# A change to a kernel

A Trainium2 kernel in raw Bass. Each change is traced through the code before it is run; then its result is given, and at the end why.

## The inputs

From the reference program:

~~~python
D_MODEL = 1024
BATCH = 1
SEQ = 256
DEPTH = 2
N_MIXERS = 2
N_HEADS = 8
HEAD_DIM = D_MODEL // N_HEADS
ATTN_WIDTH = N_HEADS * HEAD_DIM
BLOCK = 256
TOPK_BLOCKS = 3
QUERY_CHUNK = 32
CONV_WIDTH = 3
D_FF = int(math.ceil((8 * D_MODEL / 3) / 256) * 256)
N_ATTN_LAYERS = (DEPTH + 1) // 2
N_CONV_LAYERS = DEPTH // 2
EPS = 1e-6
N_A_LAYERS = DEPTH // 2
N_B_LAYERS = DEPTH - N_A_LAYERS
MIX_W = D_MODEL
MEM_LEN = 256
MEM_HEADS = 4
MEM_HEAD_DIM = 64
MEM_W = MEM_HEADS * MEM_HEAD_DIM
SEQ_MIX_W = MIX_W - MEM_W
HGRN_EXPAND = 128
HGRN_HEADS = SEQ_MIX_W // HGRN_EXPAND
HGRN_DK = HGRN_EXPAND
HGRN_DV = SEQ_MIX_W // HGRN_HEADS
HGRN_CHUNK = 64
SB_HEAD_DIM = 64
SB_HEADS = SEQ_MIX_W // SB_HEAD_DIM
SB_BLOCK = 128
A_IN_W = 4 * SEQ_MIX_W + MEM_W
B_IN_W = SEQ_MIX_W + MEM_W
N_GROUPS = 4
EXPERTS_PER_GROUP = 4
N_EXPERTS = N_GROUPS * EXPERTS_PER_GROUP
TOP_K_IN_GROUP = 2
D_EXPERT = 256
DEEPNORM_ALPHA = (2 * DEPTH) ** 0.25
DEEPNORM_BETA = (8 * DEPTH) ** -0.25
def setup_inputs(seed=0):
    out = dict(first_inputs(seed))
    for name, value in second_inputs(seed + 1).items():
        if name != "x":
            out[name + "_2"] = value
    return out
def setup_inputs(seed=0):
    import zlib
    import numpy as np
    out = dict(_drawn_inputs(seed))
    spreads = {}
    factors = {'norm_mix': 3.464,
     'norm_ffn': 4.515,
     'q_gain': 8.0,
     'k_gain': 8.0,
     'mem_2': 3.461,
     'a_gnorm_2': 8.0,
     'w_mem_kv_2': 2.999,
     'b_group_2': 8.0,
     'b_router_2': 8.0}
    for name, (base, spread) in spreads.items():
        noise = np.random.default_rng([zlib.crc32(name.encode()), seed]).standard_normal(out[name].shape)
        drawn = base * np.exp(spread * noise) if base else spread * noise
        out[name] = __import__('jax').numpy.asarray(drawn.astype(out[name].dtype))
    for name, factor in factors.items():
        out[name] = (out[name] * factor).astype(out[name].dtype)
    return out
~~~

## The kernel

This version passes the check below. Parts that the changes do not touch are left out, as marked.

~~~python
import math
from contextlib import ExitStack, contextmanager
import concourse.bass as bass
from concourse import mybir
F32 = mybir.dt.float32
F32R = mybir.dt.float32r
U8 = mybir.dt.uint8
I32 = mybir.dt.int32
ALU = mybir.AluOpType
ACT = mybir.ActivationFunctionType
AX = mybir.AxisListType
P = 128
S = 256
TT = S // P
D = 1024
KT = D // P
NC = 512
UK = 4
RAW = 6
SPL = 3
DEPTH = 2
# ... lines 22 to 25 left out
NEXP = 16
GRP = 4
OVER = GRP - 1
NTILE = NEXP + OVER
# ... lines 30 to 32 left out
EPS = 1e-6
LN_EPS = 1e-5
ALPHA = (2 * DEPTH) ** 0.25
SLOT0 = 1024.0
class Count:
    def __init__(self, sem):
        self.sem, self.n, self.per, self.it = sem, 0, 0, None
    def value(self, ahead=0):
        return self.n + ahead if self.it is None else self.it * self.per + (self.n + ahead)
    def up(self, by=1):
        self.n += by
        return self.value()
# ... lines 45 to 73 left out
def build(nc, A, out):
    ctx = ExitStack()
    with ctx:
        def sb(name, shape, dt=F32):
            return ctx.enter_context(nc.sbuf_tensor(name, shape, dt))
        def sem(name):
            return ctx.enter_context(nc.semaphore(name))
        raw = [sb(f"raw{i}", [P, UK, NC]) for i in range(RAW)]
        wh = [sb(f"w_high{i}", [P, UK, NC], F32R) for i in range(SPL)]
        wl = [sb(f"w_low{i}", [P, UK, NC], F32R) for i in range(SPL)]
        xs = sb("x_rows", [P, TT, D])
# ... lines 85 to 88 left out
        mem_h, mem_l = (nc.alloc_sbuf_tensor_at(name, [P, KT, S], F32R, offset=features_at + i * KT * S * 4)
# ... lines 90 to 93 left out
        W = sb("scratch", [P, 41 * 256])
# ... lines 95 to 109 left out
        st = sb("stats", [P, 65])
# ... lines 111 to 130 left out
        lnv = W[:, 0:8 * 256].rearrange("p (g n) -> p g n", g=2)
# ... lines 132 to 150 left out
        ps = ctx.enter_context(nc.psum_tensor("ps", [P, 8, 512], F32))
# ... lines 152 to 158 left out
        row_loaded = sem("row_loaded")
# ... lines 160 to 165 left out
        h_split = sem("h_split")
        l_split = sem("l_split")
        unit_used = sem("unit_used")
        act_step = sem("act_step")
        dve_step = sem("dve_step")
# ... lines 171 to 177 left out
        root_ready = sem("root_ready")
        stat_ready = sem("stat_ready")
        x0_ready = sem("x0_ready")
        row0_ready = sem("row0_ready")
# ... lines 182 to 191 left out
        x_ready = sem("x_ready")
# ... lines 193 to 243 left out
        sel_turns = sem("sel_turns")
        turns_taken = sem("turns_taken")
        turn_high = sem("turn_high")
        y_high = sem("y_high")
        y_low = sem("y_low")
        y_half = sem("y_half")
        scaled0 = sem("scaled0")
        scattered = sem("scattered")
        scores_cleared = sem("scores_cleared")
# ... lines 253 to 258 stand in the diff
        used_until = PLAN["end"]
        first_rows = [cring[:, 0, :, :].rearrange("p k n -> p (k n)"), cring[:, 1, :, :].rearrange("p k n -> p (k n)"),
                      W[:, 16 * 256:24 * 256], W[:, 24 * 256:32 * 256], Z[:, :], FT[:, 8:16, :].rearrange("p k t -> p (k t)"),
                      FT[:, 0:8, :].rearrange("p k t -> p (k t)"), cring[:, 1, :, :].rearrange("p k n -> p (k n)")]
        silu_wide = W[:, 32 * 256:33 * 256].rearrange("p (k m) -> p k m", k=KT)
        mod_rows = FT[:, 0:2, :].rearrange("p a t -> p (a t)")
        levels_in = FT[:, 16:20, :].rearrange("p a t -> p (a t)")
        def layer0_acc(c):
            return accw[:, c - 4 if c < 6 else c - 2, :]
        def mod(which):
# ... lines 269 to 277 left out
        def moba_wave(w):
# ... lines 279 to 284 left out
            return dict(heads=heads, w=3 * P, spans=((0, P), (P, 3 * P)), turns=((0, 0), (P, P), (2 * P, 2 * P)),
                        blk=2 * w, nb=2, rows=P, turned=[two_rows(x) for x in (W[:, 20 * 256:24 * 256], W[:, 16 * 256:20 * 256], spare, W[:, 20 * 256:24 * 256])],
                        prob=[two_rows(spare), tv[:, :, NC:2 * NC], two_rows(Z[:, 0:1024]), two_rows(Z[:, 1024:2048])][w])
        def mem_wave(l, w):
            heads = []
            for a in range(2):
                r = slice(64 * a, 64 * a + 64)
# ... lines 292 to 296 left out
            places = [W[:, o * 256:o * 256 + 1024].rearrange("p (a c) -> p a c", a=2) for o in (16, 20)] if l else \
                [FT[:, 12:16, :].rearrange("p (a k) t -> p a (k t)", a=2), tv[:, :, 0:NC]]
# ... lines 299 to 351 left out
        def _(sp):
            xr = A["x"].rearrange("b (t p) d -> p (b t) d", p=P)
            wa = A["w_ada"][0].rearrange("(k p) n -> p k n", p=P)
            def first_ada(k):
                sp.dma_start(first_rows[k], wa[:, k, 0:4 * NC]).then_inc(ada_first[k], 16)
# ... lines 357 to 359 left out
            sp.dma_start(xs[:, :, :], xr).then_inc(x_loaded, 16)
# ... lines 361 to 364 left out
            hsp, lsp = Count(h_split), Count(l_split)
            n = [0]
            def load(src_a, src_b, dst_a, dst_b, j=0):
                u = n[0] + j
                slot = u % RAW
                if u >= RAW or hsp.it is not None:
                    sp.wait_ge(h_split, hsp.up())
                    sp.wait_ge(l_split, lsp.up())
                sp.dma_start(dst_a(raw[slot]), src_a).then_inc(raw_loaded[slot], 16)
                sp.dma_start(dst_b(raw[slot]), src_b).then_inc(raw_loaded[slot], 16)
# ... lines 375 to 490 left out
            xrd = Count(x_ready)
# ... lines 492 to 497 left out
        def _(pool):
            used = Count(ada_used)
# ... lines 500 to 519 left out
            xrd = Count(x_ready)
# ... lines 521 to 550 left out
            def apply_rows(turns):
                pool.wait_ge(x_ready, xrd.up())
                pool.wait_ge(xt_ready, 4 * turns - 4)
                first = {7: 1, 9: GRP + 1}
# ... lines 555 to 583 left out
        def _(act):
            step = Count(act_step)
            hsp, used = Count(h_split), Count(unit_used)
# ... lines 587 to 589 left out
            def split(j=0, waited=False):
                u = n[0] + j
                if u >= LIMIT:
                    return
                w = widths.get(u, NC)
                loaded = 32 * (u // RAW + 1)
                act.wait_ge(raw_loaded[u % RAW], loaded if hsp.it is None else hsp.it * 32 + loaded)
                if u >= SPL and not waited:
                    act.wait_ge(unit_used, used.up())
                act.activation(wh[u % SPL][:, :, 0:w], raw[u % RAW][:, :, 0:w], ACT.Copy).then_inc(h_split, 1)
                hsp.up()
# ... lines 601 to 605 left out
            rtr, xrd, x0r = Count(root_ready), Count(x_ready), Count(x0_ready)
            evac = Count(lin_evac)
            eps_col = {EPS: st[:, 60:61], LN_EPS: st[:, 61:62]}
            stat = Count(stat_ready)
# ... lines 610 to 612 left out
            def root_table():
                act.activation(st[:, 63:64], st[:, 60:61], ACT.Sqrt).then_inc(act_step, 1)
                act.wait_ge(act_step, step.up())
            sc0 = Count(scaled0)
            def ln_stats():
                root_table()
                act.wait_ge(stat_ready, stat.up())
                act.activation(st[:, 2:3], st[:, 57:58], ACT.Sqrt, bias=eps_col[LN_EPS]).then_inc(root_ready, 1)
                act.wait_ge(root_ready, rtr.up())
            def ln_rest(scale0=True):
                if scale0:
                    act.wait_ge(stat_ready, stat.up())
                    act.activation(xs[:, 0, :], xs[:, 0, :], ACT.Identity, bias=st[:, 6:7], scale=st[:, 4:5]).then_inc(scaled0, 1)
                    act.wait_ge(scaled0, sc0.up())
                act.wait_ge(stat_ready, stat.up())
                act.activation(st[:, 3:4], st[:, 59:60], ACT.Sqrt, bias=eps_col[LN_EPS]).then_inc(root_ready, 1)
                act.wait_ge(root_ready, rtr.up())
# ... lines 630 to 637 left out
            def rms_quarters():
                for a in range(2):
                    for t in range(TT):
                        c = slice(a * NC, (a + 1) * NC)
                        last = a == t == 1
# ... lines 643 to 736 left out
            def exps(waves, banks, w):
                act.wait_ge(nmax_ready, nmx.up())
                for a in range(2):
                    for t, (c0, c1) in enumerate(waves[w]["spans"]):
                        c = 4 * (w % 2) + 2 * a + t
                        i = act.activation(waves[w]["prob"][:, a, c0:c1], score_banks(w, banks)[:, a, c0:c1], ACT.Exp,
                                           bias=st[:, 8 + c:9 + c], accum_out=st[:, 16 + c:17 + c])
# ... lines 744 to 999 left out
            def root_logs(a):
                act.wait_ge(sq_sum, sqs.up())
                act.activation(two_heads(kd, a), ps[:, a, :].rearrange("p (b t) -> p b t", t=S), ACT.Ln, bias=eps_col[EPS],
                               scale=1.0 / P).then_inc(act_step, 1)
# ... lines 1004 to 1032 left out
            def moe(ph, scale, shift):
# ... lines 1034 to 1075 left out
                def over_in():
                    act.wait_ge(over_gathered, ovg.up())
                    for k in range(KT):
                        i = act.activation(in_windows[:, GRP, k, :], ps[:, 4 + k // 4, (k % 4) * P:(k % 4 + 1) * P], ACT.Identity,
                                           bias=shift[:, k:k + 1], scale=scale[:, k:k + 1])
# ... lines 1081 to 1089 left out
                def y_out(w):
                    act.wait_ge(unit_used, PLAN[ph] + 3 * (GRP * w + GRP - 1) + 5)
# ... lines 1092 to 1125 left out
                act.wait_ge(unit_used, PLAN[ph] + 3 * NTILE)
# ... lines 1127 to 1132 left out
            act.wait_ge(x_ready, xrd.up())
# ... lines 1134 to 1136 left out
            act.wait_ge(unit_used, PLAN["mem1"] + 2)
            mem_out_of(1)
            def kv_done(c):
                act.wait_ge(unit_used, PLAN["kv"] + 2 * c + 2)
            zr, lr, lar, ar = Count(s_ready), Count(l_ready), Count(la_ready), Count(a_ready)
            zr.n = len(MOBA) + len(MEM[0]) + len(MEM[1])
            def sb_abs(w):
                act.wait_ge(s_ready, zr.up())
                act.activation(sb_buf(w), sb_scores(w), ACT.Abs).then_inc(act_step, 1)
                act.wait_ge(act_step, step.up())
            def sb_exp(w):
                act.activation(sb_buf(w), sb_buf(w), ACT.Exp, scale=-1.0).then_inc(act_step, 1)
                act.wait_ge(act_step, step.up())
            def sb_log(w):
                act.activation(sb_buf(w), sb_buf(w), ACT.Ln, bias=1.0).then_inc(l_ready, 1)
# ... lines 1152 to 1157 left out
            features(18, 2, ACT.Copy, last=False, scale=64 ** -0.5)
# ... lines 1159 to 1171 left out
            features(0, 4, ACT.Copy, scale=64 ** -0.5)
# ... lines 1173 to 1178 left out
            features(4, 2, ACT.Copy, last=False, scale=64 ** -0.5)
# ... lines 1180 to 1196 left out
                    act.wait_ge(a_ready, ar.up())
                if i >= 3:
                    head_out(sb_out(i - 3), hh[:, i - 3, :])
                if i == 5:
                    act.activation(hh[:, HG:HG + 2, :], FT[:, 18:20, :], ACT.Copy).then_inc(hh_ready, 1)
                    hhr.up()
                if i == 6:
                    ahead(PLAN["wo2"])
            ahead(PLAN["wo2"] + 2)
            router_high()
# ... lines 1207 to 1214 stand in the diff
            hsp, lsp = Count(h_split), Count(l_split)
            n = [0]
            LIMIT = PLAN["end"]
            widths = narrow_units()
            def split(j=0):
                u = n[0] + j
                if u >= LIMIT:
                    return
                w = widths.get(u, NC)
                dve.wait_ge(h_split, hsp.up())
                dve.tensor_tensor(wl[u % SPL][:, :, 0:w], raw[u % RAW][:, :, 0:w],
                                             wh[u % SPL][:, :, 0:w].bitcast(F32), ALU.subtract).then_inc(l_split, 1)
                lsp.up()
            def ahead(upto):
                while n[0] < upto + SPL:
                    split()
                    n[0] += 1
            rtr, xrd, x0r = Count(root_ready), Count(x_ready), Count(x0_ready)
# ... lines 1233 to 1237 left out
            dve.memset(st[:, 61:62], LN_EPS).then_inc(dve_step, 1)
# ... lines 1239 to 1265 left out
            dve.tensor_scalar(scol[:, :], scol[:, :], 1.0, None, ALU.add).then_inc(dve_step, 1)
            dve.wait_ge(dve_step, step.up())
            dve.reciprocal(scol[:, :], scol[:, :]).then_inc(dve_step, 1)
# ... lines 1269 to 1290 left out
            def mod_cols(layer, which, bank):
# ... lines 1292 to 1296 left out
                dve.tensor_tensor(modB[:, o], m[:, 0:8], b[:, 0:8], ALU.add).then_inc(dve_step, 1)
                dve.wait_ge(dve_step, step.up())
                dve.tensor_tensor(modA[:, o], m[:, 8:16], b[:, 8:16], ALU.add).then_inc(dve_step, 1)
                dve.wait_ge(dve_step, step.up())
                dve.scalar_tensor_tensor(modA[:, o], modA[:, o], 1.0, gain, ALU.add, ALU.mult).then_inc(mod_taken, 1)
                dve.wait_ge(mod_taken, mtk.up())
            def mod_gate(g, bank):
                dve.wait_ge(mod_sums, msum.up())
                dve.tensor_tensor(gb[:, g, :], ps[:, bank:bank + 2, :].rearrange("p a b -> p (a b)"), gb[:, g, :], ALU.add).then_inc(mod_taken, 1)
                dve.wait_ge(mod_taken, mtk.up())
            def rms_apply():
                dve.wait_ge(root_ready, rtr.up())
                dve.reciprocal(st[:, 4:6], st[:, 2:4]).then_inc(dve_step, 1)
                dve.wait_ge(dve_step, step.up())
                dve.tensor_scalar(tv[:, 0, :], xs[:, 0, :], st[:, 4:5], None, ALU.mult).then_inc(dve_step, 1)
                dve.wait_ge(dve_step, step.up())
                dve.tensor_scalar(tv[:, 1, :], xs[:, 1, :], st[:, 5:6], None, ALU.mult).then_inc(xn_ready, 1)
                dve.wait_ge(xn_ready, xn.up())
            def rms_halves(between=None):
                for t in range(TT):
                    dve.wait_ge(root_ready, rtr.up())
                    dve.reciprocal(st[:, 4 + t:5 + t], st[:, 2 + t:3 + t]).then_inc(dve_step, 1)
                    dve.wait_ge(dve_step, step.up())
                    dve.tensor_scalar(tv[:, t, :], xs[:, t, :], st[:, 4 + t:5 + t], None, ALU.mult).then_inc(xn_ready, 1)
# ... lines 1321 to 1323 left out
                dve.wait_ge(xn_ready, xn.value())
            def bank_k(g):
                return ps[:, 4 + g, :].rearrange("p (k t) -> p k t", k=2)
            def low(g, bank=4):
                dve.wait_ge(hh_ready, hhr.up())
                dve.tensor_tensor(hl[:, 2 * g:2 * g + 2, :], bank_k(g + bank - 4),
                                            hh[:, 2 * g:2 * g + 2, :].bitcast(F32), ALU.subtract).then_inc(h_ready, 1)
                hr.up()
            def transposed_mod(scale, shift):
# ... lines 1333 to 1341 left out
                dve.wait_ge(v_ready, v.value())
# ... lines 1343 to 1367 left out
            r0r = Count(row0_ready)
# ... lines 1369 to 1442 left out
            def add_gated(g, after):
                for a in range(2):
                    for t in range(TT):
# ... lines 1446 to 1454 left out
                        last = a == t == 1
# ... lines 1456 to 1595 left out
            for m in (1, 2, 4, 8, 16, 32):
                pairs = block_decay(m).rearrange("p h (b c) -> p h b c", c=2)
                dve.tensor_tensor(block_decay(2 * m), pairs[:, :, :, 0], pairs[:, :, :, 1],
                                  ALU.add).then_inc(sums_ready if m == 32 else dve_step, 1)
# ... lines 1600 to 1639 left out
            dve.tensor_tensor(hl[:, HG:HG + 2, :], FT[:, 18:20, :], hh[:, HG:HG + 2, :].bitcast(F32), ALU.subtract).then_inc(ol_ready, 1)
# ... lines 1641 to 1653 left out
            def outs_low(a):
                dve.wait_ge(hh_ready, hhr.up())
                dve.tensor_tensor(two_heads(hl, a), two_heads(sfx, a), two_heads(hh, a).bitcast(F32), ALU.subtract).then_inc(ol_ready, 1)
# ... lines 1657 to 1664 left out
            stat = Count(stat_ready)
            lnd, r1r, x0s, x1s = Count(ln_applied), Count(row1_ready), Count(x0_summed), Count(x1_summed)
            rwc, rwlr = Count(rw_high), Count(rw_low)
            def router_gain(layer):
                dve.wait_ge(row_loaded, (208, 336)[layer])
# ... lines 1670 to 1674 left out
                if layer == 0:
                    dve.wait_ge(small_loaded, 32)
                    dve.scalar_tensor_tensor(slot_tri[:, :], ident[:, :], SLOT0, mstrict[:, 0:P], ALU.mult, ALU.add).then_inc(dve_step, 1)
                    step.up()
                    dve.tensor_tensor(join[:, :], ident[0:40, 0:20], ident[0:40, 20:40], ALU.add).then_inc(dve_step, 1)
                    step.up()
            def router_low():
                dve.wait_ge(rw_high, rwc.up())
                dve.tensor_tensor(rwl, rw_gained, rwh.bitcast(F32), ALU.subtract).then_inc(rw_low, 1)
                rwlr.up()
            def post_norm(after, last=False):
# ... lines 1686 to 1688 left out
                def quarter(t, a):
                    if t == a == 1:
                        if scattered_rows:
                            dve.wait_ge(row1_ready, r1r.up())
                        else:
                            dve.wait_ge(unit_used, PLAN[after])
                    elif a or scattered_rows:
                        dve.wait_ge(row0_ready, r0r.up())
                    else:
                        dve.wait_ge(unit_used, PLAN[after] - 2)
                    x = xs[:, t, a * NC:(a + 1) * NC]
                    done, count = ((dve_step, step), (x1_summed if t else x0_summed, x1s if t else x0s))[a]
                    dve.scalar_tensor_tensor(x, x, ALPHA, ps[:, 4 + 2 * t + a, :], ALU.mult, ALU.add).then_inc(done, 1)
                    dve.wait_ge(done, count.up())
                def quarter_stats(t, a):
                    o = 32 + 12 * t + 6 * a
                    dve.bn_stats(st[:, o:o + 6], xs[:, t, a * NC:(a + 1) * NC]).then_inc(dve_step, 1)
                    step.up()
                def token_stats(t):
                    dve.wait_ge(dve_step, step.value())
                    dve.bn_aggr(st[:, 56 + 2 * t:58 + 2 * t], st[:, 32 + 12 * t:44 + 12 * t]).then_inc(stat_ready, 1)
                    dve.wait_ge(stat_ready, stat.up())
                def token_terms(t):
                    dve.wait_ge(root_ready, rtr.up())
                    dve.reciprocal(st[:, 4 + t:5 + t], st[:, 2 + t:3 + t]).then_inc(dve_step, 1)
                    dve.wait_ge(dve_step, step.up())
                    dve.scalar_tensor_tensor(st[:, 6 + t:7 + t], st[:, 56 + 2 * t:57 + 2 * t], -1.0, st[:, 4 + t:5 + t], ALU.mult, ALU.mult).then_inc(stat_ready, 1)
                    stat.up()
                def router_terms():
                    base = rt[:, 928:948]
                    dve.wait_ge(router_shift, rsum.value(1))
                    dve.tensor_tensor(base, ps[:, 6, 20:40], rbias, ALU.add).then_inc(dve_step, 1)
                    dve.wait_ge(stat_ready, stat.value())
                    dve.wait_ge(dve_step, step.up())
                    for t in range(TT):
                        dve.scalar_tensor_tensor(rt[:, 960 + 20 * t:980 + 20 * t], ps[:, 6, 0:20], st[:, 6 + t:7 + t], base, ALU.mult, ALU.add) \
# ... lines 1725 to 1734 stand in the diff
                quarter(0, 1)
                quarter_stats(0, 1)
                token_stats(0)
                if not scattered_rows:
                    token_terms(0)
                quarter(1, 1)
                if after == "kv":
# ... lines 1742 to 1759 stand in the diff
                    router_terms()
                    xrd.up()
                    return
                ahead(PLAN["mem1"])
                dve.wait_ge(root_ready, rtr.up())
                dve.reciprocal(st[:, 5:6], st[:, 3:4]).then_inc(dve_step, 1)
                dve.wait_ge(dve_step, step.up())
                dve.tensor_scalar(xs[:, 1, :], xs[:, 1, :], st[:, 58:59], st[:, 5:6], ALU.subtract, ALU.mult).then_inc(x_ready, 1)
                dve.wait_ge(x_ready, xrd.up())
# ... lines 1769 to 1777 left out
            def sort_in():
                dve.wait_ge(router_sums, rsum.up())
                dve.tensor_copy(router_out, ps[0:40, 5, 0:S]).then_inc(sums_out, 1)
                dve.wait_ge(router_turned, rsum.value())
                for t in range(TT):
                    dve.scalar_tensor_tensor(lg[:, 20 * t:20 * t + 20], ps[:, 3, 20 * t:20 * t + 20], st[:, 4 + t:5 + t],
                                             rt[:, 960 + 20 * t:980 + 20 * t], ALU.mult, ALU.add).then_inc(dve_step, 1)
                    step.up()
                dve.wait_ge(dve_step, step.value())
# ... lines 1787 to 1796 left out
                dve.tensor_tensor(g3(ex), g3(lg), mx.unsqueeze(2).to_broadcast([P, 10, 4]), ALU.subtract).then_inc(router_ready, 1)
                dve.wait_ge(router_ready, rin.up())
                def rows_rest(i):
                    ks = slice(UK * i, UK * i + UK)
                    dve.tensor_tensor(rows_l[i], x_parts[:, ks, :, :], rows_h[:, ks, :, :].bitcast(F32), ALU.subtract).then_inc(rows_low, 1)
# ... lines 1802 to 1805 left out
                sums, in_least = ps[:, 3, 80:140].rearrange("p (r c) -> p r c", c=NEXP + GRP), rt[:, 840:888].rearrange("p (r e) -> p r e", r=3)
                of_least, others = rt[:, 896:908].rearrange("p (r g) -> p r g", r=3), by_tile(rt[:, 912:920])
                dve.wait_ge(pos_ready, psr.up())
                dve.scalar_tensor_tensor(g3(negs), g3(sums[:, 2, 0:NEXP]), -4.0, group_ids[:, 24:28].unsqueeze(1).to_broadcast([P, GRP, 4]),
                                         ALU.mult, ALU.add).then_inc(dve_step, 1)
# ... lines 1811 to 1815 left out
                dve.tensor_tensor(in_least, sums[:, :, 0:NEXP], least.unsqueeze(1).to_broadcast([P, 3, NEXP]), ALU.mult).then_inc(dve_step, 1)
                done()
                dve.tensor_reduce(of_least, in_least.rearrange("p r (g e) -> p r g e", e=4), AX.X, ALU.add).then_inc(dve_step, 1)
                done()
                dve.tensor_tensor(others, sums[:, 0:TT, NEXP:NEXP + GRP], of_least[:, 0:TT, :], ALU.subtract).then_inc(dve_step, 1)
                done()
                dve.tensor_tensor(others, others, of_least[:, TT:TT + 1, :].to_broadcast([P, TT, GRP]), ALU.add).then_inc(dve_step, 1)
# ... lines 1823 to 1834 left out
                dve.wait_ge(sel_ready, sel.value())
# ... lines 1836 to 1838 left out
            def over_selection():
# ... lines 1840 to 1842 left out
                dve.tensor_scalar(over, over, -float(P), None, ALU.add).then_inc(dve_step, 1)
# ... lines 1844 to 1847 left out
            def over_start():
                many, base, last, at = rt[:, 352:356], rt[:, 360:361], rt[:, 361:362], rt[:, 468:484]
                behind, three, four = rt[:, 364:367], rt[:, 368:371], rt[:, 372:376]
                dve.tensor_reduce(many, g3(negs), AX.X, ALU.add).then_inc(dve_step, 1)
# ... lines 1852 to 1858 left out
                dve.tensor_reduce(last, at, AX.X, ALU.max).then_inc(dve_step, 1)
# ... lines 1860 to 1864 left out
                dve.tensor_scalar(three, group_ids[:, 28:28 + OVER], base, None, ALU.add).then_inc(dve_step, 1)
                done()
                dve.tensor_scalar(behind, three, last, None, ALU.is_ge).then_inc(dve_step, 1)
                done()
                dve.tensor_tensor(three, three, behind, ALU.add).then_inc(dve_step, 1)
# ... lines 1870 to 1872 left out
                dve.wait_ge(over_ready, ovr.value())
                gate = slot_gate[:, NEXP:NTILE]
                dve.tensor_tensor(three, four[:, 1:4], four[:, 0:3], ALU.subtract).then_inc(dve_step, 1)
# ... lines 1876 to 1878 left out
                dve.tensor_tensor(gate, three, four[:, 0:3], ALU.add).then_inc(dve_step, 1)
# ... lines 1880 to 1883 left out
            def best_two():
# ... lines 1885 to 1889 left out
                dve.tensor_reduce(g3(beaten), pairs.rearrange("p g j i -> p g i j"), AX.X, ALU.add).then_inc(dve_step, 1)
                done()
                dve.tensor_reduce(g3(beats), pairs, AX.X, ALU.add).then_inc(dve_step, 1)
                done()
                dve.tensor_tensor(beats, beats, beaten, ALU.subtract).then_inc(dve_step, 1)
# ... lines 1895 to 1897 left out
            def gates():
                sums = rt[:, 256:266]
                dve.wait_ge(exp_ready, exr.up())
                dve.tensor_reduce(sums, g3(ex), AX.X, ALU.add).then_inc(dve_step, 1)
# ... lines 1902 to 1904 left out
                dve.tensor_reduce(mx, g3(best), AX.X, ALU.add).then_inc(dve_step, 1)
                done()
                dve.reciprocal(mx, mx).then_inc(dve_step, 1)
                done()
                dve.reciprocal(sums, sums).then_inc(dve_step, 1)
                done()
                share = by_tile(rt[:, 272:280])
                dve.tensor_tensor(share, group_hot, by_tile(sums)[:, :, 0:1].to_broadcast([P, TT, GRP]), ALU.mult).then_inc(dve_step, 1)
# ... lines 1913 to 1919 left out
            def gates_in():
# ... lines 1921 to 1923 left out
                dve.tensor_reduce(rt[:, 372:376], ps[:, 3, 128:128 + NEXP].rearrange("p (g e) -> p e g", e=4), AX.X, ALU.add).then_inc(dve_step, 1)
                done()
            moes = [0]
            def moe(ph, scale, shift):
                def window_in(w, ks=slice(0, KT)):
                    dve.wait_ge(window_high, whi.up())
                    dve.tensor_tensor(window_h(hl, w)[:, ks, :], in_windows[:, w, ks, :], window_h(hh, w)[:, ks, :].bitcast(F32),
                                      ALU.subtract).then_inc(window_ready, 1)
# ... lines 1932 to 1937 left out
                def low_part():
                    dve.wait_ge(ah_ready, ahr.up())
                    dve.tensor_tensor(al[:, :, 0:P], ps[:, 1, 0:S].rearrange("p (k s) -> p k s", k=2),
                                      ah[:, :, 0:P].bitcast(F32), ALU.subtract).then_inc(a_split, 1)
                    asp.up()
                def y_out(w):
                    dve.wait_ge(y_high, yhi.up())
                    dve.tensor_tensor(window_h(hl, w), ps[:, 2:4, :].rearrange("p a (k s) -> p (a k) s", s=P),
                                      window_h(hh, w).bitcast(F32), ALU.subtract).then_inc(y_low, 1)
# ... lines 1947 to 1950 left out
                for k in (2, 3):
                    i = dve.tensor_scalar(in_windows[:, 0:2, k, :], gather_bank(k).rearrange("p (w s) -> p w s", w=2),
                                          scale[:, k:k + 1], shift[:, k:k + 1], ALU.mult, ALU.add)
                i.then_inc(shared_windows, 1)
                window_in(0, slice(0, UK))
                ahead(PLAN[ph] - 1)
                window_in(0, slice(UK, KT))
# ... lines 1958 to 1964 left out
                split()
                n[0] += 2
                moes[0] += 2
                for c in range(1, NTILE):
                    w, e = divmod(c, GRP)
                    low_part()
                    if c == 1:
                        split(-1)
                    split()
                    product(c)
                    split(1)
                    if e == 0:
                        y_out(w - 1)
                    if c < NTILE - 1:
                        split(2)
                    n[0] += 3
                    if c == 3:
                        over_start()
# ... lines 1983 to 1994 stand in the diff
            transposed_mod(*ln_cols(1, 0))
            lr, spr = Count(l_ready), Count(sp_ready)
            rr, lar = Count(rest_ready), Count(la_ready)
            def sb_soft(w):
                nb = sb_buf(w)
                diagonal = nb.rearrange("p a (c t) -> p a c t", c=3)[:, :, 0:3:2, :]
                dve.wait_ge(l_ready, lr.up())
                dve.scalar_tensor_tensor(nb, sb_scores(w), 0.0, nb, ALU.max, ALU.add).then_inc(dve_step, 1)
                dve.wait_ge(dve_step, step.up())
                dve.tensor_tensor(diagonal, diagonal, mstrict[:, 0:P].unsqueeze(1).unsqueeze(1).to_broadcast([P, 2, 2, P]),
                                  ALU.mult).then_inc(sp_ready, 1)
                dve.wait_ge(sp_ready, spr.up())
            def sb_logs(w):
                dve.wait_ge(rest_ready, rr.up())
                dve.scalar_tensor_tensor(sb_buf(w), sb_scores(w), 0.0, nstrict.unsqueeze(1).to_broadcast([P, 2, 384]),
                                         ALU.min, ALU.add).then_inc(la_ready, 1)
# ... lines 2011 to 2023 left out
            for i in range(2, SBH // 2 + 3):
# ... lines 2025 to 2030 left out
                if i == 6:
                    dve.wait_ge(hh_ready, hhr.up())
                    dve.tensor_tensor(hl[:, HG:HG + 2, :], FT[:, 18:20, :], hh[:, HG:HG + 2, :].bitcast(F32), ALU.subtract).then_inc(ol_ready, 1)
# ... lines 2034 to 2037 left out
            post_norm("end", last=True)
        @block.tensor
        def _(pe):
            lsp, used = Count(l_split), Count(unit_used)
            n = [0]
            def mm3(o, h1, l1, h2, l2, start, stop):
                pe.matmul(o, h1, h2, start=start, stop=False, skip_group_check=True)
                pe.matmul(o, h1, l2, start=False, stop=False, skip_group_check=True)
                return pe.matmul(o, l1, h2, start=False, stop=stop, skip_group_check=True)
            def unit_rows(u, bank, k0, w, first, last, rows0=False, fresh=()):
                pe.wait_ge(l_split, lsp.up())
                for t in range(TT):
                    for k in range(UK):
                        tok = slice(t * P, (t + 1) * P)
# ... lines 2052 to 2056 left out
                    if rows0 and t == 0:
                        i.then_inc(row0_ready, 1)
                        r0r.up()
                i.then_inc(unit_used, 1)
# ... lines 2061 to 2064 left out
            def unit_features(u, b0, nb, k0, first, last, fresh=False, x=(hh, hl)):
                for b in range(nb):
                    o = ps[:, b0 + b // 2, (b % 2) * S:(b % 2 + 1) * S]
                    for k in range(UK):
                        bank_of_h(fresh and b == 0, k)
                        c0 = 0
                        cs = slice(c0 + b * P, c0 + (b + 1) * P)
# ... lines 2072 to 2074 left out
            evac, r0r = Count(lin_evac), Count(row0_ready)
            lin, flip = [0], [0]
            def chunk(kind, w=NC, fresh=False, between=None):
# ... lines 2078 to 2080 left out
                for q in range(2):
                    if kind == "rows":
                        unit_rows(n[0], lambda t: ps[:, pair + t, :], UK * q, w, q == 0, q == 1)
                    else:
                        pe.wait_ge(l_split, lsp.up())
                        unit_features(n[0], pair, w // P, UK * q, q == 0, q == 1, fresh).then_inc(unit_used, 1)
# ... lines 2087 to 2091 left out
            hr, xrd = Count(h_ready), Count(x_ready)
# ... lines 2093 to 2178 left out
            def scores(waves, banks, w):
                for a, m in enumerate(waves[w]["heads"]):
                    bank = score_banks(w, banks)[:, a, :]
                    for c0, c1, x, y in m["scores"]:
                        i = pe.matmul(bank[:, c0:c1], x, y, start=True, stop=not m["masked"], skip_group_check=True)
                        if m["masked"]:
                            i = pe.matmul(bank[:, c1 - P:c1], ident[:, :], mcausal[:, :], start=False, stop=True,
                                          skip_group_check=True)
# ... lines 2187 to 2212 left out
            def mixed_chunk(pair, after_unit):
                pe.wait_ge(lin_evac, evac.up())
                for q in range(2):
                    pe.wait_ge(l_split, lsp.up())
                    unit_features(n[0], pair, 2, UK * q, q == 0, q == 1)
                    for t in range(TT):
                        for k in range(UK):
                            tok = slice(t * P, (t + 1) * P)
# ... lines 2221 to 2228 left out
            def half_rows(bank, k0, t, first, last):
                if t == 0:
                    pe.wait_ge(l_split, lsp.up())
                u, tok = n[0] % SPL, slice(t * P, (t + 1) * P)
# ... lines 2233 to 2276 left out
            def head_rows(c, q):
                pe.wait_ge(l_split, lsp.up())
                u = n[0] % SPL
                for t in range(TT):
                    tok = slice(t * P, (t + 1) * P)
# ... lines 2282 to 2332 left out
            def ffn(ph, chunks, fresh=True, before_last=None, with_mem=False):
                def gate_up(j, fresh=False):
                    for q in range(2):
                        pe.wait_ge(l_split, lsp.up())
                        u = n[0] + j + q
                        for t in range(TT):
                            for k in range(UK):
                                bank_of_h(fresh and t == 0, k)
                                tok = slice(t * P, (t + 1) * P)
                                i = mm3(ps[:, t, :], hh[:, UK * q + k, tok], hl[:, UK * q + k, tok],
                                        wh[u % SPL][:, k, :], wl[u % SPL][:, k, :], q == 0 and k == 0, q == 1 and k == UK - 1)
                        i.then_inc(unit_used, 1)
# ... lines 2345 to 2353 left out
                def down(j, first, last):
                    pe.wait_ge(a_split, asp.up())
                    pe.wait_ge(l_split, lsp.up())
# ... lines 2357 to 2359 left out
                    for t, k, h in order:
                        tok = slice(t * P, (t + 1) * P)
# ... lines 2362 to 2364 left out
                        if last and k == 1 and not t == h == 1:
                            i.then_inc(row0_ready, 1)
                            r0r.up()
                    i.then_inc(unit_used, 1)
# ... lines 2369 to 2412 left out
            for c in range(6):
# ... lines 2414 to 2418 left out
                elif c == 3:
# ... lines 2420 to 2422 left out
            for q in range(2):
                pe.wait_ge(h_ready, hr.up())
                for c in range(2):
                    unit_rows(n[0], lambda t: ps[:, 4 + 2 * t + c, :], UK * q, NC, q == 0, q == 1, c == q == 1)
# ... lines 2427 to 2433 left out
            def mem_block(q, b, pair):
                if b == 0:
                    pe.wait_ge(l_split, lsp.up())
                u, tok = n[0] % SPL, slice((b - 2) * P, (b - 1) * P)
                for k in range(UK):
                    m_h, m_l, w_h, w_l = mem_h[:, UK * q + k, :], mem_l[:, UK * q + k, :], wh[u][:, k, :], wl[u][:, k, :]
                    first, last = q == k == 0 and b % 2 == 0, q == 1 and k == UK - 1
                    if b < 2:
                        cs = slice(b * P, (b + 1) * P)
                        i = mm3(ps[:, pair, b * S:(b + 1) * S], w_h[:, cs], w_l[:, cs], m_h, m_l, first, last)
                    else:
                        i = mm3(ps[:, pair + 1, (b - 2) * S:(b - 1) * S], m_h[:, tok], m_l[:, tok], w_h[:, 256:512], w_l[:, 256:512], first, last)
                if b == 3:
                    i.then_inc(unit_used, 1)
# ... lines 2448 to 2453 stand in the diff
            pe.wait_ge(x_ready, 4)
            transposes(xs, range(4))
            for b in range(4):
                mem_block(1, b, 2)
            flip[0] = 1
            chunk("features", fresh=True)
            chunk("features", between=lambda: mem_scores(0, 14))
            chunk("features", between=lambda: mem_turns(0, 0))
            mem_turns(0, 1)
            mixed_chunk(2, lambda w: mem_outs(0, w))
# ... lines 2464 to 2466 left out
            def gate_block(i):
# ... lines 2468 to 2470 left out
                if b == 0:
                    if q == 0:
                        pe.wait_ge(lin_evac, evac.up())
                    pe.wait_ge(l_split, lsp.up())
                u, cs = n[0] % SPL, slice(b * P, (b + 1) * P)
                o = ps[:, (0 if c else 2) + b // 2, (b % 2) * S:(b % 2 + 1) * S]
                for k in range(UK):
                    j = mm3(o, wh[u][:, k, cs], wl[u][:, k, cs], hh[:, UK * q + k, :], hl[:, UK * q + k, :],
                            q == 0 and k == 0 and b % 2 == 0, q == 1 and k == UK - 1)
                if b == blocks - 1:
                    j.then_inc(unit_used, 1)
                    used.up()
# ... lines 2483 to 2488 left out
            for l in range(9):
                for u in range(2):
# ... lines 2491 to 2494 left out
                    elif l >= 1:
                        pe.wait_ge(lev_taken, levt.up())
                    o = level_bank(l, u)
                    for j in range(3):
                        h = 3 * u + j
                        if l < 8:
                            for t in range(TT):
                                tok = slice(t * P, (t + 1) * P)
                                c = (j % 2) * S + t * P
                                i = pe.matmul(ps[:, o + j // 2, c:c + P], kk[:, h, tok], (qd if l else q)[:, h, tok], start=True, stop=True)
# ... lines 2505 to 2512 left out
                    elif piece < 14:
# ... lines 2514 to 2521 left out
            for h in range(HG):
# ... lines 2523 to 2526 left out
                pe.matmul(o[:, 0:P], v0, scD[:, h, 0:P], start=True, stop=True, skip_group_check=True)
                pe.matmul(o[:, P:S], v0, scX[:, h, :], start=True, stop=False, skip_group_check=True)
                i = pe.matmul(o[:, P:S], v1, scD[:, h, P:S], start=False, stop=True, skip_group_check=True)
# ... lines 2530 to 2533 left out
                    pe.wait_ge(lin_evac, lin[0])
                    head_squares(0)
            head_squares(1)
            keep_busy(3, 3)
            head_squares(2)
            keep_busy(4, 3)
            out_rows(fresh=True)
            sc0 = Count(scaled0)
            x0s, x1s = Count(x0_summed), Count(x1_summed)
# ... lines 2543 to 2550 stand in the diff
                    if t:
                        pe.wait_ge(x_ready, count)
                    else:
                        pe.wait_ge(scaled0, sc0.up())
                        pe.wait_ge(x1_summed, x1s.value())
                    for g in (0, 2, 1, 3):
                        for k in range(2):
                            c = (2 * g + k) * P
                            i = pe.transpose(ps[:, 4 + g, k * S + t * P:k * S + (t + 1) * P], xs[:, t, c:c + P], ident[:, :])
# ... lines 2560 to 2562 left out
                    if t == 0:
                        mem_block(1, 0, 0)
                for b in range(1, 4):
                    mem_block(1, b, 0)
            def turn_sums():
                for t in range(TT):
                    pe.wait_ge(x1_summed if t else x0_summed, (x1s if t else x0s).up())
                    for g in range(4):
                        for k in range(2):
                            c = (2 * g + k) * P
                            i = pe.transpose(ps[:, g, k * S + t * P:k * S + (t + 1) * P], xs[:, t, c:c + P], ident[:, :])
# ... lines 2574 to 2576 left out
            def router():
                pe.wait_ge(rw_low, rwlr.up())
                for k in range(KT):
                    i = pe.matmul(ps[:, 6, 0:40], ones[:, :], rw_both[:, k, :], start=k == 0, stop=k == KT - 1, skip_group_check=True)
                i.then_inc(router_shift, 1)
                for k in range(KT):
                    bank_of_h(True, k)
                    pe.matmul(ps[0:40, 5, 0:S], rwr[:, k, :], hh[:, k, :], start=k == 0, stop=False, skip_group_check=True)
                    i = pe.matmul(ps[0:20, 5, 0:S], rwh[:, k, :], hl[:, k, :], start=False, stop=k == KT - 1, skip_group_check=True)
# ... lines 2586 to 2588 left out
                pe.wait_ge(sums_out, rsum.value())
                for t in range(TT):
                    i = pe.matmul(ps[:, 3, 20 * t:20 * t + 20], router_out[:, t * P:(t + 1) * P], join[:, :], start=True, stop=True,
                                  skip_group_check=True)
# ... lines 2593 to 2597 left out
            thi, ylo, sct, r1r = (Count(x) for x in (turn_high, y_low, scattered, row1_ready))
            def moe():
                all_ones = ones[:, :]
                def sort_in():
                    pe.matmul(ps[:, 2, 0:P], all_ones, slot_tri[:, :], start=True, stop=True, skip_group_check=True)
# ... lines 2603 to 2606 left out
                    pe.matmul(p0, slot_tri[:, :], c0, start=True, stop=False, skip_group_check=True)
                    pe.matmul(p1, all_ones, c0, start=False, stop=False, skip_group_check=True)
                    pe.matmul(both, all_ones, c0, start=False, stop=False, skip_group_check=True)
# ... lines 2610 to 2670 left out
                def gate_up(c):
                    w = c // GRP
                    for q in range(2):
                        if c % GRP == 0 and (q == 0 or c == 0):
                            pe.wait_ge(window_ready, wrd.up())
                        pe.wait_ge(l_split, lsp.up())
# ... lines 2677 to 2689 left out
                def down(c):
                    first, last = c % GRP == 0, c % GRP == GRP - 1 or c == NTILE - 1
# ... lines 2692 to 2770 left out
            def sb_outs(w):
# ... lines 2772 to 2774 left out
                for a in range(2):
# ... lines 2776 to 2778 left out
                    j = pe.matmul(o[:, P:S], tv[:, 1, 64 * h:64 * h + 64], nb[:, S:S + P], start=False, stop=True,
                                  skip_group_check=True)
# ... lines 2781 to 2848 left out
~~~

## The check

Each version is built for the chip and then run in the instruction-level simulator with its race detector on. The run must end, and the outputs must be finite and agree with the reference within bounds. A version can fail by a data race, a semaphore race, a deadlock, NaN or inf, wrong values, a read of memory that it has not written, or a refusal by the build. The simulator fills memory that was never written with NaN and refuses most reads of bytes that still belong to an earlier tile.

## Change 1, to the kernel above

~~~diff
--- before.py
+++ after.py
@@ -253,6 +253,8 @@
         late_taken = sem("late_taken")
         row1_ready = sem("row1_ready")
         x0_summed = sem("x0_summed")
+        last_row = sem("last_row")
+        last_mean = sem("last_mean")
         x1_summed = sem("x1_summed")
         mem_kept = [nc.dram_tensor(f"mem_kept_{name}", [P, KT, S], F32, kind="Internal").ap() for name in ("high", "low")]
         block = ctx.enter_context(nc.Block())
@@ -1207,8 +1209,27 @@
             ahead(PLAN["wo2"] + 3)
             expert_norm()
             moe("moe1", *ln_cols(0, 1))
-            ln_stats()
-            ln_rest(False)
+            root_table()
+            sums, means = st[:, 32:34], st[:, 34:36]
+            junk = raw[0][:, 0:2, :].rearrange("p k n -> p (k n)")
+            for a in range(2):
+                half = slice(a * NC, (a + 1) * NC)
+                act.wait_ge(last_row, a + 1)
+                act.activation(junk[:, half], xs[:, 0, half], ACT.Identity, accum_out=sums[:, a:a + 1]).then_inc(act_step, 1)
+                act.wait_ge(act_step, step.up())
+                if a:
+                    act.activation(means[:, 1:2], sums[:, 1:2], ACT.Identity, bias=means[:, 0:1], scale=-1.0 / D).then_inc(last_mean, 1)
+                    act.wait_ge(last_mean, 1)
+                else:
+                    act.activation(means[:, 0:1], sums[:, 0:1], ACT.Copy, scale=-1.0 / D).then_inc(act_step, 1)
+                    act.wait_ge(act_step, step.up())
+            act.activation(junk, xs[:, 0, :], ACT.Square, bias=means[:, 1:2], accum_out=st[:, 36:37]).then_inc(act_step, 1)
+            act.wait_ge(act_step, step.up())
+            act.activation(st[:, 2:3], st[:, 36:37], ACT.Sqrt, bias=eps_col[LN_EPS], scale=1.0 / D).then_inc(root_ready, 1)
+            act.wait_ge(root_ready, rtr.up())
+            act.wait_ge(stat_ready, stat.up())
+            act.activation(st[:, 3:4], st[:, 59:60], ACT.Sqrt, bias=eps_col[LN_EPS]).then_inc(root_ready, 1)
+            act.wait_ge(root_ready, rtr.up())
         @block.vector
         def _(dve):
             step = Count(dve_step)
@@ -1725,10 +1746,41 @@
                             .then_inc(dve_step, 1)
                         step.up()
                     dve.wait_ge(dve_step, step.value())
+                def last_rows():
+                    for t in range(TT):
+                        for a in range(2):
+                            x = xs[:, t, a * NC:(a + 1) * NC]
+                            if t == 0:
+                                dve.wait_ge(row0_ready, r0r.value(2 * a + 1))
+                            elif a:
+                                dve.wait_ge(row1_ready, r1r.up())
+                            dve.scalar_tensor_tensor(x, x, ALPHA, ps[:, 4 + 2 * t + a, :], ALU.mult, ALU.add) \
+                                .then_inc(dve_step if t else last_row, 1)
+                            if t:
+                                dve.wait_ge(dve_step, step.up())
+                    quarter_stats(1, 0)
+                    quarter_stats(1, 1)
+                    token_stats(1)
+                    dve.wait_ge(row_loaded, 368)
+                    dve.wait_ge(last_mean, 1)
+                    for t in range(TT):
+                        x = xs[:, t, :]
+                        centred = x if t else raw[1][:, 0:2, :].rearrange("p k n -> p (k n)")
+                        mean = st[:, 58:59] if t else st[:, 35:36]
+                        dve.scalar_tensor_tensor(centred, x, mean, lnv[:, 0, :], ALU.subtract if t else ALU.add, ALU.mult).then_inc(dve_step, 1)
+                        dve.wait_ge(dve_step, step.up())
+                        dve.wait_ge(root_ready, rtr.up())
+                        dve.reciprocal(st[:, 4 + t:5 + t], st[:, 2 + t:3 + t]).then_inc(dve_step, 1)
+                        dve.wait_ge(dve_step, step.up())
+                        dve.scalar_tensor_tensor(x, centred, st[:, 4 + t:5 + t], lnv[:, 1, :], ALU.mult, ALU.add).then_inc(x_ready, 1)
+                        dve.wait_ge(x_ready, xrd.up())
                 if not scattered_rows:
                     ahead(PLAN[after] - 2)
                     router_gain(0 if after == "moe0" else 1)
                     router_low()
+                if last:
+                    last_rows()
+                    return
                 for t in range(TT):
                     quarter(t, 0)
                     quarter_stats(t, 0)
@@ -1742,18 +1794,6 @@
                     token_terms(0)
                 quarter_stats(1, 1)
                 token_stats(1)
-                if last:
-                    dve.wait_ge(row_loaded, 368)
-                    for t in range(TT):
-                        x = xs[:, t, :]
-                        dve.scalar_tensor_tensor(x, x, st[:, 56 + 2 * t:57 + 2 * t], lnv[:, 0, :], ALU.subtract, ALU.mult).then_inc(dve_step, 1)
-                        dve.wait_ge(dve_step, step.up())
-                        dve.wait_ge(root_ready, rtr.up())
-                        dve.reciprocal(st[:, 4 + t:5 + t], st[:, 2 + t:3 + t]).then_inc(dve_step, 1)
-                        dve.wait_ge(dve_step, step.up())
-                        dve.scalar_tensor_tensor(x, x, st[:, 4 + t:5 + t], lnv[:, 1, :], ALU.mult, ALU.add).then_inc(x_ready, 1)
-                        dve.wait_ge(x_ready, xrd.up())
-                    return
                 if not scattered_rows:
                     transposed_plain(0)
                     token_terms(1)
@@ -1983,12 +2023,12 @@
                     if e == 2 and w < GRP:
                         window_in(w + 1)
                 low_part()
-                split(-1)
                 for h in range(2):
                     dve.wait_ge(y_high, yhi.up())
                     dve.tensor_tensor(window_h(hl, GRP)[:, 4 * h:4 * h + 4, :], ps[:, 2 + h, :].rearrange("p (k s) -> p k s", s=P),
                                       window_h(hh, GRP)[:, 4 * h:4 * h + 4, :].bitcast(F32), ALU.subtract).then_inc(y_low, 1)
                     ylo.up()
+                split(-1)
             post_norm("moe0")
             moe("moe0", *ln_cols(0, 0))
             post_norm("kv")
@@ -2448,6 +2488,32 @@
                     used.up()
                     n[0] += 1
                     lin[0] += q
+            def mem_first():
+                pe.wait_ge(h_split, lsp.value(1))
+                u = n[0] % SPL
+                for b in range(4):
+                    for k in range(UK):
+                        cs, tok = slice(b * P, (b + 1) * P), slice((b - 2) * P, (b - 1) * P)
+                        first = k == 0 and b % 2 == 0
+                        if b < 2:
+                            o = ps[:, 0, b * S:(b + 1) * S]
+                            pe.matmul(o, wh[u][:, k, cs], mem_h[:, k, :], start=first, stop=False, skip_group_check=True)
+                            pe.matmul(o, wh[u][:, k, cs], mem_l[:, k, :], start=False, stop=False, skip_group_check=True)
+                        else:
+                            o = ps[:, 1, (b - 2) * S:(b - 1) * S]
+                            pe.matmul(o, mem_h[:, k, tok], wh[u][:, k, 256:512], start=first, stop=False, skip_group_check=True)
+                            pe.matmul(o, mem_l[:, k, tok], wh[u][:, k, 256:512], start=False, stop=False, skip_group_check=True)
+                pe.wait_ge(l_split, lsp.up())
+                for b in range(4):
+                    for k in range(UK):
+                        cs, tok = slice(b * P, (b + 1) * P), slice((b - 2) * P, (b - 1) * P)
+                        if b < 2:
+                            i = pe.matmul(ps[:, 0, b * S:(b + 1) * S], wl[u][:, k, cs], mem_h[:, k, :], start=False, stop=False, skip_group_check=True)
+                        else:
+                            i = pe.matmul(ps[:, 1, (b - 2) * S:(b - 1) * S], mem_h[:, k, tok], wl[u][:, k, 256:512], start=False, stop=False, skip_group_check=True)
+                i.then_inc(unit_used, 1)
+                used.up()
+                n[0] += 1
             pe.wait_ge(lin_evac, evac.up())
             for b in range(4):
                 mem_block(0, b, 2)
@@ -2543,8 +2609,7 @@
             def after_norm(count):
                 pe.wait_ge(mem_back, 32)
                 pe.wait_ge(lin_evac, evac.up())
-                for b in range(4):
-                    mem_block(0, b, 0)
+                mem_first()
                 x0s.up()
                 x1s.up()
                 for t in range(TT):
~~~

### Trace

1. Hunks in order.
   - Two new semaphores, `last_row` and `last_mean`.
   - ScalarE tail: `ln_stats()` and `ln_rest(False)` become a row-0 statistic made with accumulators. It touches `st[:, 32:37]`, `raw[0]`, `xs[:, 0, :]`, `root_ready` and `stat_ready`.
   - VectorE: `last_rows()` is added and called when `last`. It touches banks 4 to 7, `xs`, `raw[1]`, `st`, `row0_ready` and `row1_ready`.
   - The old `if last:` block goes.
   - In VectorE's `moe`, `split(-1)` moves behind the two final `y_low` subtractions.
   - TensorE: `mem_first()` is added (banks 0 and 1, `wh`, `wl`, `mem_h`, `mem_l`).
   - `after_norm` calls it in place of four `mem_block(0, b, 0)`.

2. Semaphore count: two more names against the 256 on the core, of which some are reserved. The printed names do not come near that. The new buffers reuse `raw` and `st`, so no space grows.

3. `row0_ready` in `last_rows`. The old order of `quarter` was (0,0), (1,0), (0,1), each with `r0r.up()`, then (1,1) with `row1_ready`. So counts 1, 2, 3 released banks 4, 6, 5.
   - The new code waits `r0r.value(2 * a + 1)`: base+1 for bank 4, base+3 for bank 5.
   - Bank 6 (t=1, a=0) has no wait. Is it covered? Base+3 includes base+2, from the same TensorE queue, and the Trainium skill states that matmuls complete in program order.
   - Bank 7 waits `r1r.up()`. Each bank is therefore read only after its release. `r0r` is not advanced, but `post_norm("end", last=True)` is the final printed call.

4. `last_row`. VectorE increments it at t=0, a=0 and a=1. ScalarE waits 1, then 2, and reads `xs[:, 0, half]` of just that half. The second VectorE write is to the other half, so the overlap is disjoint. Row 1 writes wait on `dve_step` each, so `quarter_stats(1, a)` reads finished data.

5. `dve_step` and `stat_ready` counts. Two `bn_stats` raise `step` by 2, and `token_stats(1)` waits `step.value()`, then increments `stat_ready` once.
   - ScalarE formerly waited `stat.up()` twice (`ln_stats`, `ln_rest`); now it waits once, before the `st[:, 59:60]` root.
   - Previously two `token_stats` fed those waits, now one does. Base+1 on both sides.

6. Columns of `st`. `sums` is 32:34, `means` 34:36, and the square sum is 36. Row 1 `bn_stats` writes 44:56 and aggregates to 58:60. Row 0's old columns 32:44 are not written by `last_rows`.
   - Could an older VectorE read of 32:44 be pending? It belongs to an earlier `token_stats`, which VectorE waited out through `stat_ready` before ever raising `last_row`. Ordered.

7. ScalarE chain, a=0: Identity with `accum_out=sums[:, 0:1]`, wait on `act_step`, then Copy with scale -1/1024 to column 34, wait.
   - a=1: accumulate to column 33, wait, then Identity of column 33 with scale -1/1024 and bias column 34 to column 35. That gives minus the mean of 1024 elements. `last_mean` goes to 1 and ScalarE waits on it.
   - Square with that bias accumulates the sum of (x - mean)² to column 36; Sqrt uses scale 1/1024 and bias 1e-5. This equals the variance form of the aggregate.
   - Every read follows a wait on its writer. Bias and accumulator operands are legal [P,1] SBUF columns, and the Trainium skill gives `scale * in + bias` before the function.

8. `junk` in `raw[0]` and `centred` in `raw[1]`. Could a weight load or split still use them? `moe` on ScalarE waits `unit_used` at `PLAN[ph] + 3 * NTILE`, so all 57 units of the phase have been consumed. Each needed `l_split`, hence VectorE's read of `raw` and the DMA before it were done.
   - Units at or past `LIMIT = PLAN["end"]` are refused in `split`. VectorE's write to `raw[1]` comes after its own splits, each behind `h_split`, and `last_mean` brings in ScalarE's later position.
   - Square overwrites `junk` after both Identity writes were waited for. Nothing reads `junk`.

9. Final rows, t=0. VectorE waits `last_mean` 1; ScalarE got there after `last_row` 2, so both halves of `xs` row 0 are visible. It computes (x + (-mean)) * `lnv[:, 0, :]` into `raw[1]`, not in place.
   - Does Square still read `xs` row 0 when VectorE overwrites it? The overwrite follows `root_ready`, raised by the Sqrt after Square was waited for. Closed.
   - t=1: subtract column 58 in place, second `root_ready`, final write. `x_ready` rises twice as before. `lnv` is still guarded by `row_loaded` 368.
   - Cycle check: ScalarE's row-0 part needs only `last_row`, and its row-1 root needs `stat_ready`, which VectorE raises before waiting for `last_mean`. No cycle.

10. The lost increments: `quarter` raised `x0_summed` and `x1_summed` and VectorE waited on them. In the last call these vanish with their waits. The printed TensorE waiters are `turn_sums` and `after_norm`, which serve turns and routers of earlier norms.

11. Moved `split(-1)`. `ahead(PLAN[ph] - 1)` leaves n at PLAN+2. `ahead(PLAN[ph])` takes that unit and the `split()` before the chunk loop takes PLAN+3, then `n[0] += 2` gives PLAN+5.
    - At c=1 the splits cover PLAN+4 to PLAN+7; at c=9, PLAN+29 to PLAN+31; at c=18, PLAN+56 and PLAN+57, with n ending at PLAN+59.
    - So `split(-1)` is unit PLAN+58, the second beyond 3 * 19 = 57 units. Does anything before `y_low` need it? The last down uses PLAN+56. TensorE's scatter needs `y_low`, now earlier. The delayed `l_split` holds only a later load and the next phase. For moe1 it is past the limit and returns.

12. `mem_first` arithmetic. b<2: old `mm3` gave wh·mem_h, wh·mem_l, wl·mem_h. The new halves give the same three. b≥2: mem_h·wh, mem_h·wl, mem_l·wh with columns 256:512; the same set. k indices match q=0.
    - Flags: `first` holds for k=0 at b=0 (bank 0) and b=2 (bank 1). The start at b=0 clears bank 0's bits; b=1 writes columns 256 to 511 with clear bits and overwrites. The low pass adds everywhere with start=False, and `mem_block(1, b, 0)` continues likewise. No second clear hits an open group.

13. Waits of `mem_first`. `lsp.value(1)` on `h_split` is the next unit's number; both semaphores rise once per unit, as the loader's paired `hsp.up()` and `lsp.up()` show. `wl` is read only after `l_split`. The last matmul raises `unit_used`, with `used.up()` and `n[0] += 1`; the old `lin[0] += q` adds 0 for q=0.
    - Starting before `l_split`: are banks 0 and 1 free? `lin_evac` is still waited for, and VectorE's last read of bank 1 in `low_part` raises `a_split`, consumed before the last down. The final subtractions read banks 2 and 3. Other bank 0 and 1 readers lie partly in left-out lines; no printed line shows a conflict. `mem_back` 32 still guards `mem_h` and `mem_l`.

14. Weighing: no certain or possible fault stands in the printed lines. The riskiest access is VectorE's overwrite of `xs[:, 0, :]` beside ScalarE's Square, closed by `dve.wait_ge(root_ready, rtr.up())` behind the out-of-place `centred`. The second is the early start of `mem_first`, closed by `a_split` and `h_split`. The forecast is a pass, with residual doubt in the unseen users of banks 0 and 1.

Verdict before the run: it passes the check (chance of passing: 85 in 100).

### Result

The version passed the check. It also gave the right result on a Trainium2 chip.

## Why change 1 passed

A near version failed with a data race:

~~~text
RaceCondition: Single-core race (core 0)
WRITE(x_rows) without proper synchronization with prior op READ(x_rows) which is Activation instruction #713, but this WRITE is only synchronized with Activation instructions through #712.
Prior Instruction I-2904 : ACT Activation wait:S[last_mean]>=1 out=[dt.float32@raw0_set:[[2048, 128], [1, 1024]], dt.float32@stats_set+36:[[65, 128], [1, 1]]] in=[dt.float32@x_rows_set:[[2048, 128], [1, 1024]], dt.float32@stats_set+35:[[65, 128], [1, 1]], 1, 0] func=ActivationFunctionType.Square  update:S[act_step]++1
[cut]
~~~

From that version to this one:

~~~diff
--- before.py
+++ after.py
@@ -1766,11 +1766,12 @@
                     for t in range(TT):
                         x = xs[:, t, :]
+                        centred = x if t else raw[1][:, 0:2, :].rearrange("p k n -> p (k n)")
                         mean = st[:, 58:59] if t else st[:, 35:36]
-                        dve.scalar_tensor_tensor(x, x, mean, lnv[:, 0, :], ALU.subtract if t else ALU.add, ALU.mult).then_inc(dve_step, 1)
+                        dve.scalar_tensor_tensor(centred, x, mean, lnv[:, 0, :], ALU.subtract if t else ALU.add, ALU.mult).then_inc(dve_step, 1)
                         dve.wait_ge(dve_step, step.up())
                         dve.wait_ge(root_ready, rtr.up())
                         dve.reciprocal(st[:, 4 + t:5 + t], st[:, 2 + t:3 + t]).then_inc(dve_step, 1)
                         dve.wait_ge(dve_step, step.up())
-                        dve.scalar_tensor_tensor(x, x, st[:, 4 + t:5 + t], lnv[:, 1, :], ALU.mult, ALU.add).then_inc(x_ready, 1)
+                        dve.scalar_tensor_tensor(x, centred, st[:, 4 + t:5 + t], lnv[:, 1, :], ALU.mult, ALU.add).then_inc(x_ready, 1)
                         dve.wait_ge(x_ready, xrd.up())
                 if not scattered_rows:
~~~

The easiest place to break is row 0 of the last norm. ScalarE's `ACT.Square` reads `xs[:, 0, :]`, and VectorE, released by `dve.wait_ge(last_mean, 1)`, works on the same row beside it. `last_mean` is raised by the activation before the Square, so it says nothing about the Square's read.

In this version the first step writes `centred`, which for row 0 is `raw[1][:, 0:2, :]`, so it only reads `xs` beside another reader. The write into `x` comes after `dve.wait_ge(root_ready, rtr.up())`. ScalarE raises that count with the Sqrt, which it issues after `act.wait_ge(act_step, step.up())` for the Square.

The near version wrote `scalar_tensor_tensor(x, x, mean, ...)` before that wait. Its message names the pair on one side: a WRITE of `x_rows` against the READ by Activation #713, I-2904, the Square that waits `last_mean`, takes its bias from `stats_set+35` and writes its sum to `stats_set+36`, with the write synchronized only through #712. The writer is not printed, but the code leaves only that in-place first step at `t == 0`: #712 is the activation just before the Square, which raises `last_mean`, and no other write of `xs` stands between the wait on `last_mean` and the wait on `root_ready`. The differing lines move exactly that write.

The rule is the message's: a write needs an ordering after every earlier read of the bytes on another engine. The code supplies it through `root_ready`. Row 1 stays in place safely, because no printed ScalarE line of this tail reads it.

The trace in hindsight. The forecast was right. Step 9 decided it: it asked whether the Square still reads row 0 at the overwrite and closed that with `root_ready`; step 14 named the same access as riskiest. The recount agrees: `row0_ready` base+1 and base+3 for banks 4 and 5, units PLAN+56 to PLAN+58 around the moved `split(-1)`, and columns 32 to 36 clear of row 1's 44 to 55 and 58 to 59.

Step 11 rested on left-out lines for what the scatter and the last down wait for, step 13 for where `a_split` is consumed and for other users of banks 0 and 1. The pass, simulator and chip alike, shows no fault there.

To carry over. When a reduction on one engine is overlapped with an in-place step on another, check that the semaphore releasing the write is raised after the last read of those bytes, not by the instruction before it; otherwise write to a separate buffer until a later wait covers that read.
